# A change to a kernel

A Trainium2 kernel in Tile. Each change is traced through the code before it is run; then its result is given, and at the end why.

## The inputs

From the reference program:

~~~python
D_MODEL = 1024
BATCH = 1
SEQ = 1024
DEPTH = 1
CHUNK = 64
Q_BLOCK = 128
HEAD_DIM = 64
FOX_HEADS = 8
SB_HEADS = 8
FOX_WIDTH = FOX_HEADS * HEAD_DIM
SB_WIDTH = SB_HEADS * HEAD_DIM
MIX_WIDTH = FOX_WIDTH + SB_WIDTH
IN_SPLITS = (FOX_WIDTH, FOX_WIDTH, FOX_WIDTH, FOX_WIDTH, FOX_HEADS,
             SB_WIDTH, SB_WIDTH, SB_WIDTH, SB_WIDTH)
IN_WIDTH = 4 * FOX_WIDTH + FOX_HEADS + 4 * SB_WIDTH
DEEPNORM_ALPHA = (2.0 * DEPTH) ** 0.25
DEEPNORM_BETA = (8.0 * DEPTH) ** -0.25
LN_EPS = 1e-5
kernel_name = "hybrid_fox_stickbreaking_deepnorm_adaln"
_drawn_inputs = setup_inputs
def setup_inputs(seed: int = 0) -> dict:
    key = jax.random.key(seed)
    ks = jax.random.split(key, 16)
    x = jax.random.normal(ks[0], (BATCH, SEQ, D_MODEL), jnp.float32)
    c = jax.random.normal(ks[1], (BATCH, D_MODEL), jnp.float32)
    w_ada = jax.random.normal(ks[2], (DEPTH, D_MODEL, 3 * D_MODEL), jnp.float32) * (0.5 * D_MODEL ** -0.5)
    b_ada = 0.02 * jax.random.normal(ks[3], (DEPTH, 3 * D_MODEL), jnp.float32)
    col_scale = []
    for idx, w in enumerate(IN_SPLITS):
        is_value = idx in (2, 6)
        col_scale.append(jnp.full((w,), DEEPNORM_BETA if is_value else 1.0, jnp.float32))
    col_scale = jnp.concatenate(col_scale)
    w_in = jax.random.normal(ks[4], (DEPTH, D_MODEL, IN_WIDTH), jnp.float32) * (D_MODEL ** -0.5) * col_scale
    b_f = 2.0 + 0.5 * jax.random.normal(ks[5], (DEPTH, FOX_HEADS), jnp.float32)
    w_out = jax.random.normal(ks[6], (DEPTH, MIX_WIDTH, D_MODEL), jnp.float32) * (MIX_WIDTH ** -0.5) * DEEPNORM_BETA
    ln_g = 1.0 + 0.02 * jax.random.normal(ks[7], (DEPTH, D_MODEL), jnp.float32)
    ln_b = 0.02 * jax.random.normal(ks[8], (DEPTH, D_MODEL), jnp.float32)
    return {"x": x, "c": c, "w_ada": w_ada, "b_ada": b_ada, "w_in": w_in, "b_f": b_f,
            "w_out": w_out, "ln_g": ln_g, "ln_b": ln_b}
def setup_inputs(seed=0):
    import zlib
    import numpy as np
    out = dict(_drawn_inputs(seed))
    spreads = {}
    factors = {'b_ada': 8.0, 'b_f': 64.0, 'ln_g': 8.19, 'ln_b': 8.56}
    for name, (base, spread) in spreads.items():
        noise = np.random.default_rng([zlib.crc32(name.encode()), seed]).standard_normal(out[name].shape)
        drawn = base * np.exp(spread * noise) if base else spread * noise
        out[name] = __import__('jax').numpy.asarray(drawn.astype(out[name].dtype))
    for name, factor in factors.items():
        out[name] = (out[name] * factor).astype(out[name].dtype)
    return out
~~~

## The kernel

This version passes the check below. Parts that the changes do not touch are left out, as marked.

~~~python
from contextlib import ExitStack
import concourse.bass as bass
import concourse.tile as tile
from concourse import mybir
from concourse.masks import make_identity
from concourse._compat import with_exitstack
F32 = mybir.dt.float32
F32R = mybir.dt.float32r
F16 = mybir.dt.float16
BF16 = mybir.dt.bfloat16
AF = mybir.ActivationFunctionType
ALU = mybir.AluOpType
P = 128
SEQ = 1024
D = 1024
NB = 8
NPAIR = 8
# ... lines 18 to 23 left out
UP = 2.0 ** 15
FIRST_CROSSED = 2
@with_exitstack
def tile_hybrid_layer(
# ... lines 28 to 36 left out
    w_vf: bass.AP,
    w_v: bass.AP,
# ... lines 39 to 43 left out
):
    nc = tc.nc
    cp = ctx.enter_context(tc.tile_pool(name="const", bufs=1))
    sb = ctx.enter_context(tc.tile_pool(name="sb", bufs=1))
    ps = ctx.enter_context(tc.tile_pool(name="ps", bufs=1, space=bass.MemoryType.PSUM))
    dr = ctx.enter_context(tc.tile_pool(name="dr", bufs=1, space=bass.MemoryType.DRAM))
    def big(tag, bufs, name, dt=F32, shape=None):
        return sb.tile(shape or [P, 1024], dt, tag=tag, bufs=bufs, name=name)
    def att_tile(name, dt=F32):
        return big("att", 6, name, dt)
    def pt_tile(name, dt=F32R, shape=None):
        return big("pt", 3, name, dt, shape or [P, 2, 1024])
    def acc_tile(name):
# ... lines 57 to 66 stand in the diff
    FGATE = 7
    FLOG = 8
    FROW = 16
# ... lines 70 to 75 stand in the diff
            stack.enter_context(tc.issue_after(i.ins))
        return stack
    ident = cp.tile([P, P], F32, tag="ident", name="ident")
    make_identity(nc, ident)
    causal = cp.tile([P, P], F32, tag="causal", name="causal")
# ... lines 81 to 83 left out
    ones = cp.tile([P, 1], F32, tag="ones", name="ones")
    nc.gpsimd.memset(ones, 1.0)
# ... lines 86 to 92 left out
    mhalf = cp.tile([P, 1], F32, tag="mhalf", name="mhalf")
    nc.gpsimd.memset(mhalf, -0.5)
    y_dr = dr.tile([NPAIR, P, SEQ], F32, tag="y_dr", name="y_dr")
    wo_dr = dr.tile([2, NPAIR, P, D], F32, tag="wo_dr", name="wo_dr")
    f_dr = dr.tile([8, SEQ], F32, tag="f_dr", name="f_dr")
    def raw_tile(name):
        return sb.tile([P, 528], F32, tag="wraw", bufs=2, name=name)
    def ring_w(key):
        return [sb.tile([P, 528], F32R, tag=tag, bufs=RING, name=f"{tag}_{key}") for tag in ("whi", "wlo")]
    def fetch_w(key, src, n, scale=None, home=None):
        raw = raw_tile(f"raw_{key}")[:, :n]
        nc.sync.dma_start(raw, src)
        if scale is not None:
            nc.gpsimd.tensor_tensor(raw, raw, scale, op=ALU.mult)
        hi, lo = home or ring_w(key)
        nc.gpsimd.tensor_scalar(hi[:, :n], raw, 1.0, 1.0, op0=ALU.mult, op1=ALU.mult)
        nc.gpsimd.tensor_tensor(lo[:, :n], raw, hi.bitcast(F32)[:, :n], op=ALU.subtract)
        return hi, lo
    def fetch_half(p, m, h):
        return fetch_w(f"{p}_{m}_{h}", w_qkg[p, m, h], 512)
# ... lines 113 to 121 left out
    def load_x(t):
        if t == 6:
            late_x.append(pt_tile("x_67", F32))
        xi = att_tile(f"x_{t}") if t < 6 else late_x[0][:, t - 6, :]
        nc.sync.dma_start(xi, x[t * P:(t + 1) * P, :])
        xt.append(xi)
    def load_ss(kb):
        t = sb.tile([P, 2, D], F32, tag="v", bufs=3, name=f"wss_{kb}")
# ... lines 130 to 133 left out
        wss_sb.append(t)
# ... lines 135 to 143 left out
    nc.gpsimd.tensor_tensor(sc, cm, c_sb, op=ALU.mult)
    sc_all = s_tile("sc_all")
    def busy(n, acc, m=4):
        for _ in range(n):
            nc.tensor.matmul(acc.rearrange("p (a b) -> p a b", a=4)[:, :m, :], ident,
                             ident.rearrange("p (a b) -> p a b", a=1).to_broadcast([P, m, P]),
                             start=True, stop=True)
    busy(WARM[0], sc_all[:, 0, :])
    for kt in range(NB):
        nc.tensor.matmul(sc_all[:, kt // 4, kt % 4 * P:][:, :P], sc[:, kt:kt + 1].to_broadcast([P, P]), ident,
                         start=True, stop=True)
    powed, aggr = [None], [None]
    def ln_finish(st, name):
        mv = sb.tile([P, 2], F32, tag="mv", bufs=3, name=f"mv_{name}")
        aggr[0] = nc.vector.bn_aggr(mv, st)
        rs = sb.tile([P, 2], F32, tag="rs", bufs=3, name=f"rs_{name}")
        nc.gpsimd.tensor_scalar_add(rs[:, 0:1], mv[:, 1:2], EPS)
        powed[0] = nc.gpsimd.tensor_tensor(rs[:, 0:1], rs[:, 0:1], mhalf, op=ALU.pow)
        return mv, rs
    def ln_stats(src, name, behind):
        st = sb.tile([P, 3, 6], F32, tag="st", bufs=3, name=f"st_{name}")[:, :2, :]
        for h, first in enumerate(behind):
            with after(*first):
# ... lines 167 to 170 left out
    modc = cp.tile([P, NB, 2], F32, tag="modc", name="modc")
# ... lines 172 to 181 left out
        return nc.scalar.activation(xs, xs, AF.Identity, scale=rs[:, 0:1], bias=rs[:, 1:2])
# ... lines 183 to 187 left out
    def mod_piece(kb, i, h):
        w = wss_sb[kb][:, i, h * 512:h * 512 + 512]
        so_far, then = ((t[:, kb, i:i + 1] for t in ((bss_sb, modc) if h == 0 else (modc, bss_sb))))
        return nc.vector.tensor_tensor_reduce(out=w, in0=sc_all[:, h, :], in1=w, op0=ALU.mult, op1=ALU.add, scale=1.0,
                                              scalar=so_far, accum_out=then)
    def mod_part(kb, i):
        w = wss_sb[kb][:, i, :].rearrange("p (a b) -> p a b", a=2)
        return nc.vector.tensor_tensor_reduce(out=w, in0=sc_all, in1=w, op0=ALU.mult, op1=ALU.add, scale=1.0,
                                              scalar=bss_sb[:, kb, i:i + 1], accum_out=modc[:, kb, i:i + 1])
# ... lines 197 to 204 left out
    def u_turn(kb, a=0, b=512, tp=None, tiles=None):
        tp = xT[kb, a] = tp or t_tile(f"xT_{kb}_{a}")
        for t in tiles or range(a // P, b // P):
            nc.tensor.transpose(tp[:, t * P - a:t * P - a + P], xt[t][:, kb * P:(kb + 1) * P], ident)
    def u_round(kb, a=0, b=512):
        full = xT[kb, a][:, :b - a]
        m = bss_sb if kb == 1 else modc
        nc.scalar.activation(u_hi[kb][:, a:b], full, AF.Identity, scale=m[:, kb, 0:1], bias=m[:, kb, 1:2])
        return nc.scalar.activation(full, full, AF.Identity, scale=m[:, kb, 0:1], bias=m[:, kb, 1:2])
    def u_split(kb):
        full = raw_tile(f"u_full_{kb}")[:, :512]
        psum = xT.pop((kb, 0))[:, :512]
        s, b = ((bss_sb if kb == 1 else modc)[:, kb, i:i + 1] for i in range(2))
        nc.scalar.activation(u_hi[kb][:, :512], psum, AF.Identity, scale=s, bias=b)
        last = nc.scalar.activation(full, psum, AF.Identity, scale=s, bias=b)
        nc.gpsimd.tensor_tensor(u_lo[kb][:, :512], full, u_hi[kb].bitcast(F32)[:, :512], op=ALU.subtract)
        return last
    def u_rest(kb, a=0, b=512):
        return nc.vector.tensor_tensor(u_lo[kb][:, a:b], xT.pop((kb, a))[:, :b - a],
                                       u_hi[kb].bitcast(F32)[:, a:b], op=ALU.subtract)
    def evac_q(p, ch, acc, qst, heads):
        s = slice(ch * 512, ch * 512 + 512)
        for h in heads:
            r = slice(h * HD, h * HD + HD)
            o = slice((1 - h) * HD, (1 - h) * HD + HD)
            nc.scalar.activation(qst[h][r, s], acc[r, :], AF.Copy, scale=SCALE)
            nc.vector.scalar_tensor_tensor(qst[h][o, s], acc[r, :], SCALE, qst[h].bitcast(F32)[r, s],
                                           op0=ALU.mult, op1=ALU.subtract)
    def evac_k(p, ch, acc, kst, klo, heads):
        s = slice(ch * 512, ch * 512 + 512)
        for h in heads:
# ... lines 236 to 242 left out
            last = nc.vector.tensor_tensor(klo[r, s], acc[r, :], kf[r, s], op=ALU.subtract)
        return first, last
    def evac_g(p, ch, acc, sg):
        s = slice(ch * 512, ch * 512 + 512)
        first = nc.scalar.activation(sg[:, s], acc, AF.Tanh, scale=0.5)
        nc.vector.scalar_tensor_tensor(sg[:, s], sg[:, s], 1.0, acc, op0=ALU.add, op1=ALU.mult)
        return first
    def m_step(acc, tiles, kt, ch):
        hi, lo = tiles[kt // 4]
# ... lines 252 to 258 left out
    def make_q(p):
        qst[p] = [big("q", 4, f"q_{p}_{h}", F32R) for h in range(2)]
    def make_k(p):
        kst[p] = [big("k", 4, f"k_{p}_{h}", F32R) for h in range(2)]
# ... lines 263 to 272 left out
    def gen_m(p, m):
        tiles = fetch_m(p, m)
        yield
        yield
        (make_q, make_k, make_g)[m](p)
        for ch in ((1, 0) if m == 2 and p >= 4 else (0, 1)):
            acc = acc_tile(f"m_{p}_{m}_{ch}")
            for kt in range(NB):
                m_step(acc, tiles, kt, ch)
                if kt == NB - 1:
                    evac_m(p, m, ch, acc)
                yield
    fsb = cp.tile([P, 8, NB], F32, tag="fsb", name="fsb")
    flf = cp.tile([P, 1 + 8 * NB], F32, tag="flf", name="flf")
    nc.gpsimd.memset(flf[:, 0:1], 0.0)
    later = cp.tile([P, 8, NB], F32, tag="later", name="later")
    nc.gpsimd.memset(later, 1.0)
# ... lines 290 to 305 stand in the diff
        yield
# ... lines 307 to 336 stand in the diff
            v_two[g] = sb.tile([P, 2, NB, 256], F16, tag="v", bufs=3, name=f"v_g{g}")
            for i in range(2):
                vt[2 * g + i] = v_two[g][:, i]
            return
        for p in (2 * g, 2 * g + 1):
            vt[p] = sb.tile([P, NB, 256], F32R, tag="v", bufs=3, name=f"v_{p}")
    def v_tile(g, t, acc, quarters):
        n = 264 if g == 1 else 256
        ts_ = slice(t * P, (t + 1) * P)
        for kt in range(NB):
            hi, lo = quarters[kt // 2]
            s = slice((kt % 2) * n, (kt % 2) * n + n)
            nc.tensor.matmul(acc[:, :n], u_hi[kt][:, ts_], hi[:, s], start=(kt == 0), stop=False)
            nc.tensor.matmul(acc[:, :n], u_lo[kt][:, ts_], hi[:, s], start=False, stop=False)
            nc.tensor.matmul(acc[:, :n], u_hi[kt][:, ts_], lo[:, s], start=False, stop=(kt == NB - 1))
# ... lines 352 to 359 stand in the diff
            nc.scalar.activation(v5[:, :, 0::3, :], a5, AF.Copy, scale=up)
            for i in range(2):
                nc.vector.scalar_tensor_tensor(v5[:, i, 1:3, :], a5[:, i], up, v5[:, i, 0::3, :],
                                               op0=ALU.mult, op1=ALU.subtract)
        for i in range(0 if g in v_two else 2):
            v4 = vt[2 * g + i].rearrange("p t (x c) -> p t x c", c=HD)
            a4 = acc[:, i * P:(i + 1) * P].rearrange("p (x c) -> p x c", c=HD)
            v_evacs.append(nc.scalar.copy(v4[:, t, 0::3, :], a4))
            v_evacs.append(nc.vector.tensor_tensor(v4[:, t, 1:3, :], a4, v4.bitcast(F32)[:, t, 0::3, :],
                                                   op=ALU.subtract))
        if g == 1:
            nc.vector.tensor_tensor(fsb[:, :, t], acc[:, 256:264], bf_sb, op=ALU.add)
        yield
    def gen_v(g, quarters=None, tiles=range(NB)):
        n = 264 if g == 1 else 256
        if quarters is None:
            quarters = []
            for h in range(4):
                src = w_vf[h] if g == 1 else w_v[g - (g > 1), h]
                quarters.append(fetch_w(f"v{g}_{h}", src, 2 * n))
        yield
# ... lines 381 to 387 stand in the diff
        ff = fsb.rearrange("p h t -> p (h t)")
        ab = cp.tile([P, 64], F32, tag="fab", name="fab")
        lf = flf[:, 1:]
        nc.vector.scalar_tensor_tensor(ab, ff, -1.0, ff, op0=ALU.mult, op1=ALU.max)
        for _ in range(FGATE):
            yield
        with after(*gates):
            nc.scalar.activation(ab, ab, AF.Sigmoid)
            logs = nc.scalar.activation(ab, ab, AF.Ln)
        with after(logs):
            nc.scalar.activation(cm, c_sb, AF.Sigmoid)
        for _ in range(FLOG):
            yield
        with after(*lows[-1:]):
            nc.vector.scalar_tensor_tensor(lf, ff, 0.0, ab, op0=ALU.min, op1=ALU.add)
        pre = ff
        nc.vector.tensor_tensor_scan(pre, flf[:, 0:64], later.rearrange("p h t -> p (h t)"), initial=0.0,
                                     op0=ALU.add, op1=ALU.mult)
        for _ in range(FROW):
            yield
        scratch = att_tile("fscratch")
        tri, fr = scratch[:, :P], scratch[:64, P:2 * P]
# ... lines 410 to 423 stand in the diff
        yield
    fb = {}
    def load_fb(hh):
        fb[hh] = att_tile(f"fb_{hh}")
        nc.scalar.dma_start(fb[hh], f_dr[hh:hh + 1, :].to_broadcast([P, SEQ]))
# ... lines 429 to 437 left out
    room, room_at, unsent = [], [0], []
    def two_parts(u):
        n = 2 * (u[2] + 1) * P
        if not room or u == ROOMS[len(room)]:
            room.append(sb.tile([P, 4 * SEQ], F16, tag="v", bufs=3, name=f"room_{len(room)}"))
            room_at[0] = 0
        if room_at[0] + n > 4 * SEQ:
            room_at[0] = 0
        two = room[-1][:, room_at[0]:room_at[0] + n]
        room_at[0] += n
        t4 = two.rearrange("p (b x c) -> p b x c", x=2, c=P)
        return two, t4[:, :, 0, :], t4[:, :, 1, :]
    def cross(u, two):
        p, h, i = u
        j, qo = i // 2, (i % 2) * P
# ... lines 453 to 461 stand in the diff
        if p >= 4:
            if not masks:
                masks.append(pv_tile("causal_ps", 1)[:, :P])
                nc.vector.tensor_copy(masks[0], causal)
            f = fb[2 * (p - 4) + h]
            dg = slice(i * P, i * P + P)
            nc.vector.tensor_tensor(f[:, dg], f[:, dg], masks[0], op=ALU.add)
    def att_scores(u, following):
        p, h, i = u
        z = zq.pop(u)
        ke = (i + 1) * P
        ns = 1 if ke <= 512 else 2
        w = ke // ns
# ... lines 475 to 481 stand in the diff
            nc.tensor.matmul(S[:, s, :w], qst[p][h][:, qs], kst[p][h][:, ks], start=True, stop=False)
            nc.tensor.matmul(S[:, s, :w], z, klo[p][:, ks], start=False, stop=True)
        v3 = lambda a: a[:, :ke].rearrange("p (a b) -> p a b", a=ns)
        if p >= 4:
# ... lines 486 to 495 stand in the diff
            nc.vector.reciprocal(l, l)
# ... lines 497 to 506 stand in the diff
            with after(*key_casts):
                for s in halves:
                    nc.scalar.activation(kp[:, s * w:s * w + w], S[:, s, :w], AF.Sigmoid, scale=-1.0)
            key_casts.clear()
            last_act = nc.scalar.activation(v3(be), S[:, :ns, :w], AF.Sigmoid)
            gates[:] = [last_act]
            lo = ke - w
            rv = kp[:, lo:ke][:, ::-1]
            last_dve = nc.vector.tensor_tensor_scan(rv, rv, floor[:, :ke - lo], initial=0.0,
                                                    op0=ALU.mult, op1=ALU.max)
            if lo:
                rv = kp[:, :lo][:, ::-1]
                last_dve = nc.vector.tensor_tensor_scan(rv, rv, floor[:, P:P + 1].to_broadcast([P, lo]),
                                                        initial=kp[:, lo:lo + 1], op0=ALU.mult, op1=ALU.max)
            nc.gpsimd.tensor_tensor(be[:, :ke - 1], be[:, :ke - 1], kp[:, 1:ke], op=ALU.mult)
            nc.gpsimd.memset(be[:, ke - 1:ke], 0.0)
# ... lines 523 to 533 stand in the diff
        a = st_w.pop(u)
        j, qo = i // 2, (i % 2) * P
        for g in range((i // 4) + 1):
            n = min(4, i + 1 - 4 * g)
            if (p, h, j, g) not in st_pt:
                st_pt[p, h, j, g] = pt_tile(f"pt_{p}_{h}_{j}_{g}", F32R, [P, 2, 4, 256])
            hi, lo = (st_pt[p, h, j, g][:, x] for x in range(2))
            tp = t_tile(f"T_{p}_{h}_{i}_{g}")
            for b in range(n):
                kb = 4 * g + b
                nc.tensor.transpose(tp[:, b * P:(b + 1) * P], a[:, kb * P:(kb + 1) * P], ident)
            t3 = tp[:, :n * P].rearrange("p (a b) -> p a b", a=n)
            nc.scalar.copy(hi[:, :n, qo:qo + P], t3)
            lows[:] = [nc.vector.tensor_tensor(lo[:, :n, qo:qo + P], t3, hi.bitcast(F32)[:, :n, qo:qo + P],
# ... lines 548 to 554 stand in the diff
        if p >= FIRST_CROSSED:
            pt = st_pt[p, h, j]
            for kb in range(last + 1):
                q0 = P if kb == last else 0
                for x_ in range(2):
                    nc.tensor.matmul(acc[:, q0:256], vt[p][:, kb, h * P:(h + 1) * P], pt[:, 2 * kb + x_, q0:],
                                     start=(kb == 0 and x_ == 0), stop=(kb == last and x_ == 1))
            if p < 4:
                summed.append((acc, p, h, j))
# ... lines 564 to 567 left out
        for kb in range(last + 1):
            pt = st_pt[p, h, j, kb // 4][:, :, kb % 4]
            q0 = P if kb == last else 0
            nc.tensor.matmul(acc2[:, :, q0:], vt[p][:, kb, h * P:(h + 1) * P], pt[:, :, q0:],
                             start=(kb == 0), stop=(kb == last))
        if p < 4:
            summed.append((acc, p, h, j))
        else:
            att_sum(acc, p, h, j)
    def att_sum(acc, p, h, j):
        r = slice(h * HD, h * HD + HD)
        o = slice((1 - h) * HD, (1 - h) * HD + HD)
        qs = slice(j * 256, j * 256 + 256)
        ty = sb.tile([P, 512], F32, tag="ty", bufs=2, name=f"ty_{p}_{h}_{j}")
        tm, yt = ty[:, :256], ty[:, 256:]
        if p >= FIRST_CROSSED:
            cs = v_down[p // 2]
            nc.scalar.activation(tm[r, :], acc[o, :256], AF.Copy, scale=cs[o, 0:1])
            nc.vector.scalar_tensor_tensor(yt[r, :], acc[r, :256], cs[r, 0:1], tm[r, :], op0=ALU.mult, op1=ALU.add)
        else:
            nc.scalar.copy(tm[r, :], acc[o, :256])
            nc.vector.tensor_tensor(yt[r, :], acc[r, :256], tm[r, :], op=ALU.add)
            nc.vector.tensor_tensor(yt[r, :], acc[r, 256:], yt[r, :], op=ALU.add)
        nc.gpsimd.tensor_tensor(yt[r, :], yt[r, :], sgt[p][r, qs], op=ALU.mult)
        if p == NPAIR - 1:
            if not y_last:
                y_last.extend([big("sg", 2, "y7h", F32R), big("kl", 2, "y7l", F32R)])
            yh, yl = y_last
# ... lines 596 to 611 stand in the diff
    acc0 = [t_tile("st_q0"), acc_tile("st_k0"), acc_tile("st_g0"), pv_tile("st_q1"), pv_tile("st_k1", 1)]
    raw_w, split, split_at, used, early_w = {}, {}, {}, [0], []
    raws = []
    def start_raw(n):
        if used[0] % 2 == 0:
            raws.append(big("qk"[len(raws) // 4], 4, f"raws_{len(raws)}"))
# ... lines 618 to 620 left out
    def load_w4(kb, n=1):
        raw = start_raw(n).rearrange("p (m c) -> p m c", m=NW)
        src = w_qkg.rearrange("p m h k c -> (p m) h k c")[0:NW, kb // 4, :, kb % 4 * P:(kb % 4 + n) * P]
        nc.sync.dma_start(raw, src.rearrange("m k c -> k m c"))
        for d in range(n):
            raw_w["k", kb + d] = raw[:, :, d * P:(d + 1) * P]
    def load_w1(h, raw=None):
        raw = start_raw(1) if raw is None else raw
        nc.sync.dma_start(raw, w_qkg[START[NW][0], START[NW][1], h])
        raw_w["h", h] = raw.rearrange("p (m c) -> p m c", m=4)
    def start_split(key):
        if key[0] == "h" or key[1] < 3:
            hi, lo = ring_w("st" + key[0] + str(key[1]))
        else:
            if key[1] == 3:
                early_w.append(pt_tile("hw_34"))
            elif key[1] == 5:
                early_w.append(pt_tile("hw_56"))
# ... lines 639 to 642 left out
        split_at[key] = (in_turn(nc.vector.tensor_copy, h3, raw_w[key]) if key == ("k", 1)
                         else nc.scalar.copy(h3, raw_w[key]),
                         nc.gpsimd.tensor_tensor(l3, raw_w[key], h3.bitcast(F32), op=ALU.subtract))
    def start_steps(ns, accs, kb, a=0, b=512, parts=(0, 1), ends=None):
        first, last = ends or (kb == 0, kb == NB - 1)
        s = slice(a, b)
        w = {}
        for n in ns:
            hi, lo = split[("k", kb) if n < NW else ("h", kb // 4)]
            at = n if n < NW else kb % 4
            w[n] = hi[:, at * P:at * P + P], lo[:, at * P:at * P + P]
        if 0 in parts:
            for i in range(2):
                for n in ns:
                    nc.tensor.matmul(accs[n], w[n][i], u_hi[kb][:, s], start=(first and i == 0), stop=False)
        if 1 in parts:
            for n in ns:
                nc.tensor.matmul(accs[n], w[n][0], u_lo[kb][:, s], start=False, stop=last)
# ... lines 661 to 685 left out
    with after(rounded):
# ... lines 687 to 695 left out
    v0_w, v0_raw = {}, {}
    spare = big("sg", 2, "v0_w2", F32R)
    v0_home = {2: (spare[:, :512], spare[:, 512:]),
               3: [sb.tile([P, 512], F32R, tag="ty", bufs=2, name=f"v0_w3_{x}") for x in range(2)]}
    def v0_load(n):
        if n == 0:
            home = sb.tile([P, 4, 512], F32R, tag="v", bufs=3, name="v0_home")
            v0_home.update({m: (home[:, 2 * m], home[:, 2 * m + 1]) for m in range(2)})
        v0_raw[n] = start_raw(1)
        nc.sync.dma_start(v0_raw[n], w_v[0, n])
    def v0_split(n):
        hi, lo = v0_w[n] = v0_home[n]
        nc.scalar.copy(hi, v0_raw[n])
        nc.gpsimd.tensor_tensor(lo, v0_raw[n], hi.bitcast(F32), op=ALU.subtract)
    for kb in range(NB):
        last = kb == NB - 1
# ... lines 712 to 728 left out
        else:
            parts = range(2 if kb + 2 < NB else 0)
            mod_terms(kb + 2, parts[:1])
            rest = in_turn(u_rest, kb + 1)
# ... lines 733 to 775 left out
    def gate_term(kt, h):
# ... lines 777 to 779 left out
        else:
            nc.vector.scalar_tensor_tensor(gate[:, s], wg[kt][:, s], sc[:, kt:kt + 1], gate[:, s],
                                           op0=ALU.mult, op1=ALU.add)
    def gen_gate():
        b = att_tile("bg")
        nc.sync.dma_start(b, b_gate.to_broadcast([P, D]))
        for _ in range(GATE):
            yield
        parts = []
        for h in range(2):
            s = slice(h * 512, h * 512 + 512)
            hi, lo = (t[:, :512] for t in ring_w(f"gate_{h}"))
            nc.gpsimd.tensor_scalar(hi, gate[:, s], 1.0, 1.0, op0=ALU.mult, op1=ALU.mult)
            nc.gpsimd.tensor_tensor(lo, gate[:, s], hi.bitcast(F32), op=ALU.subtract)
            parts.append((hi, lo))
            for _ in range(4):
                yield
        for h in range(2):
            s = slice(h * 512, h * 512 + 512)
            gp = t_tile(f"gate_{h}")
            for i, part in enumerate(parts[h]):
                nc.tensor.matmul(gp, half.to_broadcast([P, P]), part, start=(i == 0), stop=(i == 1))
            nc.vector.scalar_tensor_tensor(gate[:, s], b[:, s], 0.5, gp, op0=ALU.mult, op1=ALU.add)
            yield
            yield
# ... lines 805 to 808 left out
    late_acc = s_tile("st_late")
    def v_first(t, acc):
        for _ in v_tile(0, t, acc, v0_w):
            pass
    v_first(0, late_acc[:, 0, :])
    norm_stats(7, (v_evacs[1], aggr[0]), (v_evacs[3],))
    with after(*v_evacs):
        for t in (5, 6, 7):
            norm_x(t)
    v_first(1, t_tile("v_0_1"))
# ... lines 819 to 821 left out
    with after(*late_round(0)):
        gated = evac_m(*START[2], 0, acc0[2])
    with after(gated):
        rounded = late_round(1)
    v_first(3, acc_tile("v_0_3"))
    acc1 = [late_acc[:, 0, :], late_acc[:, 1, :], acc_tile("st_g0b")]
    evacs = [(3, 0), (3, 1), (4, 0), (4, 1)]
    for kb in range(NB):
# ... lines 830 to 832 left out
        if kb < NB - 1:
            with after(rounded[1]):
# ... lines 835 to 838 left out
        if kb < len(evacs):
            n, h = evacs[kb]
            with after(*rounded):
                evac_m(*START[n], 0, acc0[n], (h,))
    v0_w.update((n, fetch_w(f"v0_{n}b", w_v[0, n], 512)) for n in (2, 3))
    held = att_tile("st_held")
    first = nc.scalar.copy(held[:, :512], acc1[0])
    last = nc.vector.tensor_copy(held[:, 512:], acc1[1])
    with after(first, last):
        evac_m(*START[2], 1, acc1[2])
    with after(last):
# ... lines 850 to 854 left out
    def gen_rest():
        accs = {n: acc_tile(f"st_{n}b") for n in (3, 4)}
        order_of = {3: (3, 4, 5, 6, 7, 0, 1, 2), 4: range(NB)}
        for n in (3, 4):
            for j, kb in enumerate(order_of[n]):
                start_steps((n,), accs, kb, 512, 1024, ends=(j == 0, j == NB - 1))
                if j == NB - 1:
                    evac_m(*START[n], 1, accs[n])
                yield
    bf_sb = cp.tile([P, 8], F32, tag="bf", name="bf_sb")
    nc.sync.dma_start(bf_sb, b_f.to_broadcast([P, 8]))
    start_order.__exit__(None, None, None)
    wo = {}
    def load_wo(pr):
        hi = big(f"u{pr}", 1, f"woh_{pr}", F32R)
        lo = big(f"v{pr}", 1, f"wol_{pr}", F32R)
        nc.sync.dma_start(hi.bitcast(F32), wo_dr[0, pr])
        nc.sync.dma_start(lo.bitcast(F32), wo_dr[1, pr])
        wo[pr] = (hi, lo)
    def gen_split_out():
        for pr in range(NPAIR):
            for h in range(2):
# ... lines 877 to 884 stand in the diff
    def load_ln():
        lgb[0] = sb.tile([P, 2, D], F32, tag="v", bufs=3, name="lngb")
        nc.sync.dma_start(lgb[0][:, 0, :], ln_g.to_broadcast([P, D]))
        nc.sync.dma_start(lgb[0][:, 1, :], ln_b.to_broadcast([P, D]))
    y_t = {}
    def load_y(t):
        ts_ = slice(t * P, (t + 1) * P)
        for p0, n in ((0, 4), (4, 3)):
            raw = raw_tile(f"yr_{t}_{p0}")[:, :n * P]
            nc.sync.dma_start(raw.rearrange("p (a q) -> p a q", q=P),
                              y_dr[p0:p0 + n, :, ts_].rearrange("a p q -> p a q"))
            hi, lo = y_t[t, p0 // 4] = ring_w(f"y_{t}_{p0}")
            nc.gpsimd.tensor_scalar(hi[:, :n * P], raw, 1.0, 1.0, op0=ALU.mult, op1=ALU.mult)
            nc.gpsimd.tensor_tensor(lo[:, :n * P], raw, hi.bitcast(F32)[:, :n * P], op=ALU.subtract)
    o_acc = {}
    OUT_ORDER = (6, 7, 4, 5, 2, 3, 0, 1)
    def groups(t):
# ... lines 902 to 908 stand in the diff
        else:
            yh, yl = (v[:, pr % 4 * P:][:, :P] for v in y_t[t, pr // 4])
        hi, lo = wo[pr]
        s = slice(*groups(t)[h])
        acc = acc[:, :s.stop - s.start]
        nc.tensor.matmul(acc, yh, hi[:, s], start=(pr == 0), stop=False)
        nc.tensor.matmul(acc, yl, hi[:, s], start=False, stop=False)
        nc.tensor.matmul(acc, yh, lo[:, s], start=False, stop=(pr == NPAIR - 1))
    res = {}
    def o_half(t, h):
# ... lines 919 to 921 left out
        if h == 0:
            xr = big("k", 4, f"xr_{t}")
            nc.sync.dma_start(xr, x[ts_, :])
            res[t] = (att_tile(f"r_{t}"), xr, sb.tile([P, 3, 6], F32, tag="st", bufs=3, name=f"st_b{t}")[:, :ng, :])
        r, xr, st = res[t]
        last = t == OUT_ORDER[-1]
        acc = o_acc[t, h][:, :s.stop - s.start]
        to = acc if last else r[:, s]
        nc.vector.scalar_tensor_tensor(to, xr[:, s], ALPHA, acc, op0=ALU.mult, op1=ALU.add)
        nc.vector.bn_stats(st[:, h, :], to)
        if h == ng - 1:
            mv, rs = ln_finish(st, f"b{t}")
            cuts = [slice(*g) for g in groups(t)]
            mid = [o_acc[t, j][:, :c.stop - c.start] if last else r[:, c] for j, c in enumerate(cuts)]
            def first(j):
                nc.vector.scalar_tensor_tensor(mid[j], mid[j], mv[:, 0:1], lgb[0][:, 0, cuts[j]],
                                               op0=ALU.subtract, op1=ALU.mult)
            def second(c, m):
                nc.vector.scalar_tensor_tensor(r[:, c], m, rs[:, 0:1], lgb[0][:, 1, c], op0=ALU.mult, op1=ALU.add)
            def shared(c, m):
                nc.scalar.activation(r[:, c], m, AF.Copy, scale=rs[:, 0:1])
                nc.gpsimd.tensor_tensor(r[:, c], r[:, c], lgb[0][:, 1, c], op=ALU.add)
            if not last:
# ... lines 945 to 961 left out
            rest = slice(cuts[1].start, c.stop)
            nc.sync.dma_start(out[ts_, rest], r[:, rest])
    def gen_out_first(t):
        for h in range(2):
            for pr in range(NPAIR - 1):
                o_step(t, h, pr)
                yield
    def gen_out_last(t):
        for h in range(2):
            o_step(t, h, NPAIR - 1)
            o_half(t, h)
            yield
    def gen_out(t):
        for h in range(len(groups(t))):
            for pr in range(NPAIR):
                o_step(t, h, pr)
                if pr == NPAIR - 1:
                    o_half(t, h)
                yield
    def gen_last_g(p):
        tiles = fetch_m(p, 2)
        yield
        yield
        make_g(p)
        accs = {ch: acc_tile(f"m_{p}_2_{ch}") for ch in (1, 0)}
        for n in range(NB):
            for kt, ch in ([(0, 1 - n), (1, 1 - n)] if n < 2 else [(n, 1), (n, 0)]):
                m_step(accs[ch], tiles, kt, ch)
            if n == NB - 1:
                for ch in (1, 0):
                    evac_m(p, 2, ch, accs[ch])
            load_wo(n)
# ... lines 994 to 1000 stand in the diff
        beside(chain([gen_m(4, 2), gen_m(5, 0), gen_m(5, 1), gen_m(5, 2),
                      gen_m(6, 0), gen_m(6, 1), gen_v(3), gen_m(6, 2),
                      gen_m(7, 0), gen_m(7, 1)]), gen_split_out()),
        gen_last_g(7),
    ])
# ... lines 1006 to 1013 stand in the diff
    G7 = 6
    HELD = {4: (1, 1), 5: (0, 0), 6: (1, 0), 10: (0, 1)}
    FIRST_UNITS = 5
    YLOAD = (6, 9, 12, 14, 16)
    done = [0]
    def fill(want):
        while done[0] < want:
            done[0] += 1
            next(fillers, None)
# ... lines 1023 to 1034 stand in the diff
        if p == 0:
            size[:FIRST_UNITS] = [1.5 * w for w in size[:FIRST_UNITS]]
        if p == NPAIR - 1:
            size = [1] * G7 + [0] * (16 - G7)
        for w in size:
            for _ in range(2):
                want.append(want[-1] + FILL[p] * w / (2 * sum(size)))
    want += [want[-1]] * 16
    due = {}
    for k, u in enumerate(units):
        due.setdefault(k + (LAG if u[0] < FIRST_CROSSED else LAG_CROSSED), []).append(u)
    seen = set()
    ready = []
    LAST = 16 * (NPAIR - 1)
# ... lines 1049 to 1054 stand in the diff
            else:
                while ready:
                    att_pv(*ready.pop(0))
            seen.add(u)
            if (u[0], u[1], u[2] ^ 1) in seen:
                ready.append((u[0], u[1], u[2] // 2))
                if u[0] >= FIRST_CROSSED:
                    att_pv(*ready.pop(0))
    def scores_turn(k):
        if k < len(units):
# ... lines 1065 to 1067 left out
            if k == 0:
                att_query(units[0])
            issued = att_scores(units[k], units[k + 1] if k + 1 < len(units) else None)
            if k == 16 * 4 - 1:
                att_causal(units[k + 1])
            if k in HELD:
                m, h = HELD[k]
                with after(*issued):
                    evac_m(0, m, 1, held[:, m * 512:(m + 1) * 512], (h,))
            with after(*(issued or ())):
                while summed:
                    att_sum(*summed.pop(0))
# ... lines 1080 to 1086 stand in the diff
            weights_turn(k)
            scores_turn(k)
        else:
# ... lines 1090 to 1096 stand in the diff
                next(tail, None)
        if k == LAST:
            load_y(6)
            load_ln()
        for i, d in enumerate(YLOAD):
# ... lines 1102 to 1105 left out
    for _ in tail:
        pass
    pe_order.__exit__(None, None, None)
_OUTS = [((1024, 1024), 'float32')]
def _layout(i):
# ... lines 1111 to 1114 left out
    a['c_t'] = np.asarray(i['c']).reshape(8, 128).T
# ... lines 1116 to 1130 left out
    a['w_vf'] = quarter(np.concatenate([v[1], w_in[:, 2048:2056]], 1))
    a['w_v'] = np.stack([quarter(v[g]) for g in (0, 2, 3)], 0)
# ... lines 1133 to 1137 left out
def kernel(**inputs):
# ... lines 1139 to 1145 left out
    for name, v in _layout(inputs).items():
        a = _np.ascontiguousarray(v)
        arrays[f"in_{name}_dram"] = a
        args.append(nc.dram_tensor(f"in_{name}_dram", a.shape, _mybir.dt.from_np(a.dtype), kind="ExternalInput").ap())
    for i, (shape, dtype) in enumerate(_OUTS):
        dt = _mybir.dt.from_np(_np.dtype(dtype))
        args.append(nc.dram_tensor(f"out_{i}_dram", shape, dt, kind="ExternalOutput").ap())
# ... lines 1153 to 1156 left out
~~~

## The check

Each version is built for the chip and then run in the instruction-level simulator with its race detector on. The run must end, and the outputs must be finite and agree with the reference within bounds. A version can fail by a data race, a semaphore race, a deadlock, NaN or inf, wrong values, a read of memory that it has not written, or a refusal by the build. The simulator fills memory that was never written with NaN and refuses most reads of bytes that still belong to an earlier tile. Tile gives a tile its slot at its first write; tiles of one tag take their slots in the order in which the code first writes them, while other ready work may be reordered; a deadlock over slots is found when the kernel is built. The race detector takes semaphore waits and drains, with what follows from them, as order. Queue order serves between TensorE's matmuls and transposes, except in the row-tile case below; on another engine it does not order a compute instruction's write after an earlier compute instruction's read, whatever the distance. It also counts as data races, when nothing orders them, two engines on one PSUM bank and 32-partition quadrant, reads included; two matmuls from different row tiles of one tiling mode into one bank and quadrant; and two Pool instructions in which different Q7 cores both read or both write the same 16 partitions, the cores being counted from each operand's start partition. A wait on an engine's compute instruction covers its earlier compute instructions. Most reads of SBUF or PSUM bytes last written under another tensor's name are refused, padding included.

## Change 1, to the kernel above

~~~diff
--- before.py
+++ after.py
@@ -57,10 +57,15 @@
         return ps.tile([P, 512], F32, tag="acc", bufs=2, name=name)
     def pv_tile(name, which=0):
         return ps.tile([P, 512], F32, tag=f"pv{which}", bufs=1, name=name)
+    t_pair, t_turn, s_turn = [], [0], [0]
     def t_tile(name):
-        return ps.tile([P, 512], F32, tag="T", bufs=2, name=name)
-    def s_tile(name):
-        return ps.tile([P, 2, 512], F32, tag="S", bufs=1, name=name)
+        if not t_pair:
+            t_pair.append(ps.tile([P, 2, 512], F32, tag="T", bufs=1, name="t_pair"))
+        t_turn[0] += 1
+        return t_pair[0][:, t_turn[0] % 2, :]
+    def s_tile(name, one_of=1):
+        s_turn[0] += one_of - 1
+        return ps.tile([P, 2, 512], F32, tag="ST"[s_turn[0] % 2], bufs=1, name=name)
     RING = 5
     WARM = (4, 1, 1, 1, 1)
     NORM_ON = {6: nc.vector, 7: nc.vector}
@@ -70,6 +75,7 @@
     GATE = 20
     SPACE = 10
     BEHIND = 1
+    NORM_SPACE = 3
     def after(*instructions):
         stack = ExitStack()
         for i in instructions:
@@ -290,16 +296,23 @@
     nc.gpsimd.memset(later[:, :, 0:1], 0.0)
     v_evacs = []
     v_up, v_down, v_two = {}, {}, {}
-    def range_of_u():
+    def gen_ranges():
         nc.gpsimd.tensor_copy(modc[:, 1, :], bss_sb[:, 1, :])
         m2 = rng[:, 0:2]
         nc.vector.tensor_reduce(out=m2, in_=modc.rearrange("p k i -> p i k"), op=ALU.max,
                                 axis=mybir.AxisListType.X, apply_absolute_value=True)
         nc.vector.tensor_tensor(rng[:, 2:3], m2[:, 0:1], m2[:, 1:2], op=ALU.add)
-        yield
-        yield
-        yield
-        yield
+        fr = modc.rearrange("p k i -> p (k i)")[:, :12]
+        for g in range(1, 4):
+            n = 528 if g == 1 else 512
+            for h in range(4):
+                raw = raw_tile(f"n{g}_{h}")[:, :n]
+                nc.sync.dma_start(raw, w_vf[h] if g == 1 else w_v[g - 1, h])
+                at = 4 * g - 4 + h
+                nc.vector.tensor_tensor_reduce(out=raw, in0=raw, in1=raw, op0=ALU.mult, op1=ALU.add, scale=1.0,
+                                               scalar=0.0, accum_out=fr[:, at:at + 1])
+                for _ in range(NORM_SPACE):
+                    yield
         row = t_tile("u_row")[0:1, :P]
         nc.tensor.transpose(row, rng[:, 2:3], ident)
         nc.vector.tensor_reduce(out=rng[0:1, 3:4], in_=row, op=ALU.max, axis=mybir.AxisListType.X)
@@ -307,30 +320,22 @@
         yield
         yield
         yield
-        top = t_tile("u_top")[:, 0:1]
-        nc.tensor.matmul(top, ones[0:1, :].to_broadcast([1, P]), rng[0:1, 3:4], start=True, stop=True)
-        nc.vector.tensor_scalar(rng[:, 4:5], top, 1.0e-30, None, op0=ALU.max)
-        nc.vector.reciprocal(rng[:, 4:5], rng[:, 4:5])
-    def squares(g, quarters):
-        n = 528 if g == 1 else 512
-        fr = rng[:, 5:9]
-        for h, (hi, lo) in enumerate(quarters):
-            hf = hi.bitcast(F32)[:, :n]
-            sq = v_two[g].rearrange("p i t c -> p (i t c)").bitcast(BF16)[:, -n:]
-            nc.vector.tensor_tensor_reduce(out=sq, in0=hf, in1=hf, op0=ALU.mult, op1=ALU.add, scale=1.0,
-                                           scalar=0.0, accum_out=fr[:, h:h + 1])
-    def range_of_v(g):
-        fp = t_tile(f"v_range_{g}")[:, :4]
-        nc.tensor.matmul(fp, ones.to_broadcast([P, P]), rng[:, 5:9], start=True, stop=True)
-        up, down = (rng[:, c:c + 1] for c in (7 + 2 * g, 8 + 2 * g))
-        nc.vector.tensor_reduce(out=up, in_=fp, op=ALU.add, axis=mybir.AxisListType.X)
+        ps_r = t_tile("ranges")
+        nc.tensor.matmul(ps_r[:, 0:1], ones[0:1, :].to_broadcast([1, P]), rng[0:1, 3:4], start=True, stop=True)
+        nc.tensor.matmul(ps_r[:, 4:16], ones.to_broadcast([P, P]), fr, start=True, stop=True)
+        top = rng[:, 4:5]
+        nc.vector.tensor_scalar(top, ps_r[:, 0:1], 1.0e-30, None, op0=ALU.max)
+        nc.vector.reciprocal(top, top)
+        up, down = rng[:, 5:8], rng[:, 8:11]
+        nc.vector.tensor_reduce(out=up, in_=ps_r[:, 4:16].rearrange("p (g h) -> p g h", h=4), op=ALU.add,
+                                axis=mybir.AxisListType.X)
         nc.vector.tensor_scalar(up, up, 1.0e-30, None, op0=ALU.max)
-        nc.gpsimd.tensor_tensor(up, up, mhalf, op=ALU.pow)
-        nc.gpsimd.tensor_tensor(up, up, rng[:, 4:5], op=ALU.mult)
-        nc.vector.tensor_scalar(up, up, 900.0, None, op0=ALU.mult)
+        nc.gpsimd.tensor_tensor(up, up, mhalf.to_broadcast([P, 3]), op=ALU.pow)
+        nc.gpsimd.tensor_scalar(up, up, top, 900.0, op0=ALU.mult, op1=ALU.mult)
         nc.vector.reciprocal(down, up)
         nc.vector.tensor_scalar(down, down, 1.0 / UP, None, op0=ALU.mult)
-        v_up[g], v_down[g] = up, down
+        for g in range(1, 4):
+            v_up[g], v_down[g] = up[:, g - 1:g], down[:, g - 1:g]
     rng = bss_sb.rearrange("p k i -> p (k i)")
     def make_v(g):
         if 2 * g >= FIRST_CROSSED:
@@ -352,8 +357,6 @@
             if kt in (1, 3, 5):
                 yield
         if g in v_two:
-            if t == 0:
-                range_of_v(g)
             v5 = v_two[g][:, :, t].rearrange("p i (x c) -> p i x c", c=HD)
             a5 = acc[:, :256].rearrange("p (i x c) -> p i x c", i=2, c=HD)
             up = v_up[g][:, 0:1]
@@ -381,7 +384,6 @@
         yield
         if g:
             make_v(g)
-            squares(g, quarters)
         for t in tiles:
             yield from v_tile(g, t, acc_tile(f"v_{g}_{t}"), quarters)
     def gen_forget():
@@ -410,14 +412,15 @@
         nc.gpsimd.memset(tri, 1.0)
         nc.gpsimd.affine_select(out=tri, in_=tri, pattern=[[1, P]], base=0,
                                 channel_multiplier=-1, compare_op=ALU.is_ge, fill=0.0)
-        fp = t_tile("fcum")[:, :64]
+        f_ps = s_tile("f_ps", 2)
+        fp = f_ps[:, 0, :64]
         nc.tensor.matmul(fp, tri, lf, start=True, stop=False)
         nc.tensor.matmul(fp, ones.to_broadcast([P, P]), pre, start=False, stop=True)
         fc = cp.tile([P, 64], F32, tag="fab", name="fc")
         nc.scalar.activation(fc, fp, AF.Copy, scale=-1.0)
         yield
         yield
-        ft = t_tile("frow")[:64, :P]
+        ft = f_ps[:64, 1, :P]
         nc.tensor.transpose(ft, fc, ident)
         nc.scalar.copy(fr, ft)
         nc.sync.dma_start(f_dr.rearrange("h (t p) -> (h t) p", p=P), fr)
@@ -453,9 +456,16 @@
         if (p, h, j) not in st_pt:
             st_pt[p, h, j] = pt_tile(f"pt_{p}_{h}_{j}", F16, [P, 2 * NB, 256])
         unsent.append((st_pt[p, h, j][:, :2 * i + 2, qo:qo + P], two))
-    def send():
+    owed, sent, stores = [], [], []
+    def pay(*last):
+        while owed:
+            owed.pop(0)(*last)
+    def send(k):
         while unsent:
-            nc.sync.dma_start(*unsent.pop(0), transpose=True)
+            sent[:] = [nc.sync.dma_start(*unsent.pop(0), transpose=True)]
+        while stores and stores[0][0] < k:
+            with after(*sent):
+                nc.sync.dma_start(*stores.pop(0)[1:])
     masks, scaled, lows, gates = [], [], [], []
     def att_causal(u):
         p, h, i = u
@@ -475,7 +485,7 @@
         qs = slice(i * P, i * P + P)
         if p >= 4:
             f = fb[2 * (p - 4) + h]
-        S = s_tile(f"S_{p}_{h}_{i}")
+        S = s_tile(f"S_{p}_{h}_{i}", 1 if k_of[u] < 16 * FIRST_CROSSED + LAG else 2)
         halves = range(ns) if p >= 4 else range(ns)[::-1]
         for s in halves:
             ks = slice(s * w, s * w + w)
@@ -486,10 +496,11 @@
             a = att_tile(f"a_{p}_{h}_{i}")
             nm = sb.tile([P, 1], F32, tag="nm", bufs=4, name=f"nm_{p}_{h}_{i}")
             l = sb.tile([P, 1], F32, tag="l", bufs=4, name=f"l_{p}_{h}_{i}")
-            with after(*lows[:1]):
-                nc.vector.tensor_tensor_reduce(out=v3(a), in0=S[:, :ns, :w], in1=v3(f),
+            with after(*lows):
+                reduced = nc.vector.tensor_tensor_reduce(out=v3(a), in0=S[:, :ns, :w], in1=v3(f),
                                                op0=ALU.add, op1=ALU.min, scale=-1.0, scalar=BIG,
                                                accum_out=nm)
+            pay(reduced)
             if following:
                 att_causal(following)
             nc.scalar.activation(a[:, :ke], a[:, :ke], AF.Exp, scale=-1.0, bias=nm, accum_out=l)
@@ -497,10 +508,12 @@
             nc.vector.tensor_scalar(l, l, UP, None, op0=ALU.mult)
             two, hi, lo = two_parts(u)
             ab = a[:, :ke].rearrange("p (b c) -> p b c", c=P)
-            scaled[:] = [*scaled[-3:], nc.gpsimd.tensor_scalar(hi, ab, l, 1.0, op0=ALU.mult, op1=ALU.mult)]
-            lows[:] = [*lows[-2:],
-                       nc.vector.scalar_tensor_tensor(lo, ab, l, hi, op0=ALU.mult, op1=ALU.subtract)]
-            cross(u, two)
+            scaled[:] = [*scaled[-3:], nc.scalar.activation(hi, ab, AF.Copy, scale=l)]
+            def rest(last):
+                with after(last):
+                    lows[:] = [nc.vector.scalar_tensor_tensor(lo, ab, l, hi, op0=ALU.mult, op1=ALU.subtract)]
+                cross(u, two)
+            owed.append(rest)
         else:
             kp = att_tile(f"kp_{p}_{h}_{i}")
             be = att_tile(f"be_{p}_{h}_{i}")
@@ -523,11 +536,16 @@
             if p < FIRST_CROSSED:
                 st_w[u] = be
             else:
-                two, hi, lo = two_parts(u)
                 bb = be[:, :ke].rearrange("p (b c) -> p b c", c=P)
-                nc.scalar.activation(hi, bb, AF.Copy, scale=UP)
-                lows[:] = [nc.vector.scalar_tensor_tensor(lo, bb, UP, hi, op0=ALU.mult, op1=ALU.subtract)]
-                cross(u, two)
+                def rest(last, act=None):
+                    two, hi, lo = two_parts(u)
+                    with after(*[act] if act else ()):
+                        nc.scalar.activation(hi, bb, AF.Copy, scale=UP)
+                    with after(last):
+                        lows[:] = [nc.vector.scalar_tensor_tensor(lo, bb, UP, hi, op0=ALU.mult, op1=ALU.subtract)]
+                    cross(u, two)
+                pay(last_dve, last_act)
+                owed.append(rest)
             return last_act, last_dve
     def att_transpose(u, between=()):
         p, h, i = u
@@ -548,7 +566,7 @@
                                                op=ALU.subtract)]
             while between:
                 att_pv(*between.pop(0))
-    y_last, summed = [], []
+    y_last, summed, now = [], [], [0]
     def att_pv(p, h, j):
         acc = pv_tile(f"pv_{p}_{h}_{j}")
         last = 2 * j + 1
@@ -596,16 +614,21 @@
             nc.scalar.copy(yh[r, qs], yt[r, :])
             nc.gpsimd.tensor_tensor(yl[r, qs], yt[r, :], yh.bitcast(F32)[r, qs], op=ALU.subtract)
         else:
-            nc.sync.dma_start(y_dr[p, r, qs], yt[r, :])
+            if p < FIRST_CROSSED:
+                nc.sync.dma_start(y_dr[p, r, qs], yt[r, :])
+            else:
+                stores.append((now[0], y_dr[p, r, qs], yt[r, :]))
     def chain(gens):
         for g in gens:
             yield from g
-    def beside(main, side):
+    def beside(main, *sides):
         for x_ in main:
-            next(side, None)
+            for side in sides:
+                next(side, None)
             yield
-        for _ in side:
-            pass
+        for side in sides:
+            for _ in side:
+                pass
     START = ((0, 0), (0, 1), (0, 2), (1, 0), (1, 1))
     NW = 4
     xt_early = t_tile("xT_early")
@@ -877,8 +900,8 @@
                 s = slice(h * 512, h * 512 + 512)
                 with after(*scaled[BEHIND:BEHIND + 1]):
                     hi, lo = fetch_w(f"o{pr}_{h}", w_out[pr * P:(pr + 1) * P, s], 512, gate[:, s])
-                nc.sync.dma_start(wo_dr[0, pr, :, s], hi.bitcast(F32)[:, :512])
-                nc.sync.dma_start(wo_dr[1, pr, :, s], lo.bitcast(F32)[:, :512])
+                stores.append((now[0] - 1, wo_dr[0, pr, :, s], hi.bitcast(F32)[:, :512]))
+                stores.append((now[0] - 1, wo_dr[1, pr, :, s], lo.bitcast(F32)[:, :512]))
                 for _ in range(SPACE):
                     yield
     lgb = {}
@@ -902,7 +925,7 @@
         return ((0, 512), (512, 768), (768, 1024)) if t == OUT_ORDER[-1] else ((0, 512), (512, 1024))
     def o_step(t, h, pr):
         if pr == 0:
-            o_acc[t, h] = (t_tile if h == 2 else acc_tile)(f"o_{t}_{h}")
+            o_acc[t, h] = s_tile(f"o_{t}_{h}", 2)[:, 0, :] if h == 2 else acc_tile(f"o_{t}_{h}")
         acc = o_acc[t, h]
         if pr == NPAIR - 1:
             yh, yl = (v[:, t * P:(t + 1) * P] for v in y_last)
@@ -994,7 +1017,7 @@
             yield
             yield
     fillers = chain([
-        beside(chain([gen_rest(), gen_v(0, v0_w, range(4, NB)), gen_m(1, 2)]), chain([gen_gate(), range_of_u()])),
+        beside(chain([gen_rest(), gen_v(0, v0_w, range(4, NB)), gen_m(1, 2)]), gen_gate(), gen_ranges()),
         gen_m(2, 0), gen_m(2, 1), gen_v(1),
         beside(chain([gen_m(2, 2), gen_m(3, 0), gen_m(3, 1), gen_m(3, 2)]), gen_forget()),
         gen_m(4, 0), gen_m(4, 1), gen_v(2),
@@ -1006,8 +1029,7 @@
     FILL = (52, 72, 68, 68, 72, 72, 58, 16)
     LEAD = 2
     LAG = 2
-    LAG_CROSSED = 4
-    ROOMS = ((FIRST_CROSSED, 0, 0), (6, 0, 7), None)
+    LAG_CROSSED = 5
     W0 = 100.0
     OUT0 = 4
     TAIL = (2, 2, 2, 2, 2, 2, 4, 4, 4, 4, 8)
@@ -1023,12 +1045,16 @@
     def order(p):
         if p == 0:
             return [(p, h, i + d) for i in (0, 4) for h in range(2) for d in range(4)]
+        if p < FIRST_CROSSED:
+            return [(p, h, i) for h in range(2) for i in range(NB)]
         if p < 4:
-            return [(p, h, i) for h in range(2) for i in range(NB)]
+            return [(p, h, i + d) for h in range(2) for i in (0, 6, 2, 4) for d in range(2)]
         if p < NPAIR - 1:
-            return [(p, h, i) for h in range(2) for i in reversed(range(NB))]
+            return [(p, h, i + d) for h in range(2) for i in (6, 0, 4, 2) for d in (1, 0)]
         return [(p, h, i + d) for i in reversed(range(0, NB, 2)) for h in range(2) for d in (1, 0)]
     units = [u for p in range(NPAIR) for u in order(p)]
+    k_of = {u: k for k, u in enumerate(units)}
+    ROOMS = (order(FIRST_CROSSED)[0], order(6)[0], None)
     want = [0.0]
     for p in range(NPAIR):
         size = [W0 + u[2] + 1 for u in order(p)]
@@ -1049,6 +1075,9 @@
     tail = chain([gen_out_first(6), gen_out_last(6)] + [gen_out(t) for t in OUT_ORDER[1:]])
     fill(4)
     def weights_turn(k):
+        now[0] = k
+        if k >= len(units):
+            pay(*lows)
         for u in due.get(k, ()):
             if u[0] < FIRST_CROSSED:
                 att_transpose(u, ready)
@@ -1080,7 +1109,7 @@
             if k + 1 < len(units):
                 att_query(units[k + 1])
             p, h, i = units[k]
-            if 4 <= p < NPAIR - 1 and i == 0:
+            if 4 <= p < NPAIR - 1 and units[k + 1][:2] != (p, h):
                 load_fb(2 * (p - 4) + h + 2)
     for k in range(len(units) + LAG_CROSSED):
         if k < 16 * 4:
@@ -1090,7 +1119,7 @@
             scores_turn(k)
             fill(want[2 * k + LEAD + 1])
             weights_turn(k)
-        send()
+        send(k)
         fill(want[2 * k + LEAD + 2])
         if k >= LAST + OUT0:
             for _ in range(TAIL[min(k - LAST - OUT0, len(TAIL) - 1)]):
~~~

### Trace

1. Hunks in order.
- PSUM helpers: `t_tile` now slices one [P,2,512] tile on tag T. `s_tile` picks tag S or T through `s_turn`.
- `NORM_SPACE` is added.
- `gen_ranges` replaces `range_of_u`, `squares` and `range_of_v`. It uses `wraw`, `modc` columns 0-11 and `rng` columns 0-10.
- `gen_forget` takes `f_ps` from `s_tile`.
- `send(k)` gains a deferred `stores` list.
- `att_scores` defers the low part through `owed`, and the high part moves from Pool to ScalarE for p >= 4.
- `y_dr` and `wo_dr` stores are deferred.
- `beside` takes several sides.
- The third group of the last output tile moves to `s_tile`.
- `LAG_CROSSED` becomes 5; unit orders, `ROOMS` and the `load_fb` condition change; `pay(*lows)` runs at the end.

2. PSUM total: acc 2, pv0 1, pv1 1, T one tile of 2 banks, S one tile of 2 banks. That is 8 banks of 2 KiB, exactly full, as before.

3. Can a tile on tag T be written while `t_pair` still has later users? That would be a slot deadlock. `att_scores` passes 1 while `k_of[u] < 16 * FIRST_CROSSED + LAG`, which is 34. The last `att_transpose` is unit 31, due at k=33, and `weights_turn(33)` precedes `scores_turn(34)`. The other printed `t_tile` users among the fillers are `gen_gate` and `gen_ranges`, both in the first `beside`. Its main side is 16+18+18 = 52 steps and FILL[0] is 52, so they end near k=16. The first T-tagged score tile comes at k=34, after all of them.

4. `f_ps`: fillers before `gen_forget` take 52+18+18+34 = 122 steps, and FGATE+FLOG+FROW adds 31. Step 154 falls at roughly k=37-39, so f_ps is created after k=34. It lives across two yields. Each fill in p=2 takes 68/16, or four to five steps, so at most one score tile is created between, and that one has the other tag. PE is not asked to reuse the slot before the `ft` transpose.

5. Do two long-lived `t_tile` slices collide? Before, tiles of tag T took any free slot; now the bank follows the parity of `t_turn`. `xt_early` and `st_q0` get opposite parities, being consecutive calls. `st_q0` accumulates over the start loop, and `u_turn` without `tp` would call `t_tile` again; a second such call would land on st_q0's bank and overwrite its sums. The start-loop calls of `u_turn` and their `tp` arguments are left out, so whether they do this cannot be read. The printed later users (`v_0_1`, `gp`, `row`, `ps_r`, `tp` in `att_transpose`) are read out directly after writing, and accesses within one tile are ordered bank by bank.

6. `gen_ranges`: `m2` is reduced from `modc` before columns 0-11 of `modc` are reused as `fr`, and the overlap is tracked. All 12 columns are written: at = 0..3, 4..7, 8..11. `w_v[g - 1, h]` for g=2,3 gives indices 1,2, matching `w_v[g - (g > 1), h]`. Raw is 528 wide, equal to the tile. In `ps_r` the first matmul writes column 0 and the second, with `start=True`, columns 4-15. Start clears bits, not data, as the Trainium skill's PSUM page says, so column 0 survives. K=1 and K=128 are different tiling modes. Pool touches only SBUF here. `rng` columns 5:8 and 8:11 fit in 16 columns. `v_up` is filled before `gen_v(1)`, since `beside` drains its sides.

7. Deferred halves: `rest` closes over its own call's locals. In p=2,3 `pay(last_dve, last_act)` supplies two arguments; at the 3-to-4 border `pay(reduced)` leaves `act=None`; a p>=4 `rest(last)` gets one. At k=128 `pay(*lows)` needs one entry, and `lows[:] = [...]` always holds one. `weights_turn(128)` pays unit 127 before `send(128)`, and its use is due at 132, the last trip of `range(128 + 5)`.

8. `pt` slots (3): a pair's tile is first written at k+1 and last read at k+6. New ones come at k+3 and k+5, the fourth at k+7, so three suffice. At the p=1 to 2 border, `pt_1_1_3_0` and `_1` live until the ready pop at k=37, while `pt_2_0_3` is wanted by `send(35)`. The DMA into it can wait there for a slot. The weights for gen_m(3,0) are fetched near k=33.6 and the next set near k=37.8, so PE reaches the k=37 work. No cycle appears.

9. `y_dr`: does `load_y(6)` at k=112 read before the stores? It reads columns 768-895, j=3. In p=6 h=1 the units i=7,6 are k=104,105, due at 110, and stored by `send(111)`. This is what the (6,0,4,2) order gives. The next loads start at k=118, and the last p=6 sum, at k=116, is stored by `send(117)`. `wo_dr` stores carry `now[0] - 1`, so they normally go out in the same trip; `gen_split_out` takes about 176 steps inside a longer chain before `gen_last_g`.

10. `ty` (2 slots): a sum comes about every second unit, and its store follows one trip later, so a third tile does not block. `room_1` at unit 96 waits for room_0's last DMA. That DMA needs the high and low parts of unit 95, both issued earlier, and a pt slot already taken by unit 94. Closed. `ROOMS[1]` is (6,0,7), the first unit of order(6).

11. Engine legality: `activation(hi, ab, AF.Copy, scale=l)` takes a [P,1] pointer scale and writes fp16 to SBUF, which is allowed. `o_{t}_2` takes bank 0 of a score tile after all scores are issued.

12. Weighing: every printed order closes. The riskiest new access is the parity-chosen half of `t_pair` in the start, next to `st_q0`; its deciding calls are left out, and printed lines show no collision. Next is the T-tagged score tile, closed by `k_of[u] < 16 * FIRST_CROSSED + LAG`. The forecast is a pass, with a failure as the alternative if that overwrite occurs.

Verdict before the run: it passes the check (chance of passing: 63 in 100).

### Result

The version passed the check.

## Why change 1 passed

A near version deadlocked:

~~~text
DeadlockException: Deadlock detected!
Tile causal_ps_3866 (needed by I-3867, InstTensorCopy from kernel.py::475) is waiting for a slot of tag 'pv1' of pool 'ps' (bufs=1); all of that tag's slots are held by floor_861.
Tile raw_3_2_1_2948 (needed by I-2949, InstDMACopy from kernel.py::110) is waiting for a slot of tag 'wraw' of pool 'sb' (bufs=2); all of that tag's slots are held by raw_3_1_1_2769, raw_3_2_0_2942.
Tile whi_3_1_1_2771 (needed by I-2773, InstTensorScalarPtr from kernel.py::114) is waiting for a slot of tag 'whi' of pool 'sb' (bufs=5); all of that tag's slots are held by whi_2_2_0_2390, whi_2_2_1_2396, whi_3_0_0_2572, whi_3_0_1_2578, whi_3_1_0_2765.
[cut]
~~~

From that version to this one:

~~~diff
--- before.py
+++ after.py
@@ -486,5 +486,5 @@
         if p >= 4:
             f = fb[2 * (p - 4) + h]
-        S = s_tile(f"S_{p}_{h}_{i}", 1 if p < FIRST_CROSSED else 2)
+        S = s_tile(f"S_{p}_{h}_{i}", 1 if k_of[u] < 16 * FIRST_CROSSED + LAG else 2)
         halves = range(ns) if p >= 4 else range(ns)[::-1]
         for s in halves:
@@ -1054,4 +1054,5 @@
         return [(p, h, i + d) for i in reversed(range(0, NB, 2)) for h in range(2) for d in (1, 0)]
     units = [u for p in range(NPAIR) for u in order(p)]
+    k_of = {u: k for k, u in enumerate(units)}
     ROOMS = (order(FIRST_CROSSED)[0], order(6)[0], None)
     want = [0.0]
~~~

The easiest place to break is the hand-over of tag T. The pool gives T one slot, held by `t_pair`. The first `s_tile` call with `one_of` 2 turns `s_turn` to 1, and `"ST"[1]` is T. That tile's first write must wait until every access to `t_pair` is done.

Units of p < 2 still transpose through `t_tile` with `LAG = 2`: unit 31 is due at k=33. The line `1 if k_of[u] < 16 * FIRST_CROSSED + LAG else 2` keeps scores on tag S up to k=33, so T first goes to a score tile at k=34, after `weights_turn(33)`.

The near version tested `p < FIRST_CROSSED`, which sends unit 32 to T at k=32. Unit 31's transposes at k=33 still needed `t_pair`, while PE order put them behind those scores. The build found a deadlock.

The printed waits (`causal_ps` on pv1 held by `floor`, `raw_3_2_1`, `whi_3_1_1`) are likely downstream. The message is cut and prints no T pair, so the link rests on the only differing lines. That a slot is given at the first write comes from the checker's description; the single slot of T (`bufs=1`) and the cycle come from the code.

On a chip. No chip run of this version is shown, and a pass in the simulator leaves that open.

The trace in hindsight. Step 3 decided it: 16*2+2 = 34, unit 31 due at 33.

Step 9 has two false phrases. "about 176 steps": `gen_split_out` yields 8*2*10 = 160 times. "normally go out in the same trip": this holds only for stores queued before `send(k)`. Those queued by `fill(want[2 * k + LEAD + 2])`, which follows `send(k)`, leave in the next trip.

Step 5 rested on left-out `u_turn` calls; the pass settles that no overwrite of `st_q0` changed the values beyond the bounds. Step 8 placed the weight fetches near k=33.6 and k=37.8 by estimate; the pass settles that the wait for a slot there makes no cycle.

To carry over. When a long-lived tile's only slot is later shared with another family of tiles, find the last lagged use of the old tile in loop trips, and check that the switch condition counts that lag rather than just the phase in which the unit was issued.
